# A change to a kernel

A Trainium2 kernel in Tile. Each change is traced through the code before it is run; then its result is given, and at the end why.

## The inputs

From the reference program:

~~~python
D_MODEL = 1024
BATCH = 1
SEQ = 512
DEPTH = 2
HG_HEADS = 4
HG_DIM = 64
HG_WIDTH = HG_HEADS * HG_DIM
HG_CHUNK = 64
ATT_HEADS = 4
ATT_DIM = 64
ATT_WIDTH = ATT_HEADS * ATT_DIM
IDX_HEADS = 8
IDX_DIM = 64
TOPK_MAX = 256
Q_BLOCK = 128
ROPE_THETA = 10000.0
SSM_HEADS = 8
SSM_HEADDIM = 64
SSM_WIDTH = SSM_HEADS * SSM_HEADDIM
SSM_GROUPS = 2
SSM_STATE = 128
SSM_CONV = 4
SSM_CHUNK = 128
CONV_CH = SSM_WIDTH + 2 * SSM_GROUPS * SSM_STATE
MIX_WIDTH = HG_WIDTH + ATT_WIDTH + SSM_WIDTH
IN_SPLITS = (HG_WIDTH, HG_WIDTH, HG_WIDTH, HG_WIDTH,
             ATT_WIDTH, ATT_DIM, ATT_DIM, IDX_HEADS * IDX_DIM, IDX_DIM, IDX_HEADS,
             SSM_WIDTH, CONV_CH, SSM_HEADS)
IN_WIDTH = (4 * HG_WIDTH + ATT_WIDTH + 2 * ATT_DIM + IDX_HEADS * IDX_DIM + IDX_DIM + IDX_HEADS
            + SSM_WIDTH + CONV_CH + SSM_HEADS)
D_FF = 2816
EPS = 1e-6
NEG_BIG = -1e30
kernel_name = "hybrid_hgrn2_dsa_ssd_macaron_adaln"
_drawn_inputs = setup_inputs
def setup_inputs(seed: int = 0) -> dict:
    key = jax.random.key(seed)
    ks = jax.random.split(key, 24)
    f32 = jnp.float32
    def nrm(k, shape, s):
        return jax.random.normal(k, shape, f32) * s
    x = nrm(ks[0], (BATCH, SEQ, D_MODEL), 1.0)
    c = nrm(ks[1], (BATCH, D_MODEL), 1.0)
    w_ada = nrm(ks[2], (DEPTH, D_MODEL, 9 * D_MODEL), 0.5 * D_MODEL ** -0.5)
    b_ada = nrm(ks[3], (DEPTH, 9 * D_MODEL), 0.02)
    norm_g = 1.0 + nrm(ks[4], (DEPTH, 3, D_MODEL), 0.05)
    w_ffn_gu = nrm(ks[5], (DEPTH, 2, D_MODEL, 2 * D_FF), D_MODEL ** -0.5)
    w_ffn_down = nrm(ks[6], (DEPTH, 2, D_FF, D_MODEL), D_FF ** -0.5)
    w_in = nrm(ks[7], (DEPTH, D_MODEL, IN_WIDTH), D_MODEL ** -0.5)
    w_out = nrm(ks[8], (DEPTH, MIX_WIDTH, D_MODEL), MIX_WIDTH ** -0.5)
    lb_logits = nrm(ks[9], (DEPTH, HG_WIDTH), 1.0)
    hg_norm_g = 1.0 + nrm(ks[10], (DEPTH, HG_WIDTH), 0.05)
    idx_k_norm_g = 1.0 + nrm(ks[11], (DEPTH, IDX_DIM), 0.05)
    idx_k_norm_b = nrm(ks[12], (DEPTH, IDX_DIM), 0.01)
    conv_w = nrm(ks[13], (DEPTH, SSM_CONV, CONV_CH), SSM_CONV ** -0.5)
    conv_b = nrm(ks[14], (DEPTH, CONV_CH), 0.01)
    dt0 = jnp.exp(jax.random.uniform(ks[15], (DEPTH, SSM_HEADS), f32, math.log(1e-3), math.log(1e-1)))
    dt_bias = dt0 + jnp.log(-jnp.expm1(-dt0))
    a_log = jnp.log(jax.random.uniform(ks[16], (DEPTH, SSM_HEADS), f32, 1.0, 16.0))
    d_skip = 1.0 + nrm(ks[17], (DEPTH, SSM_HEADS), 0.1)
    ssm_norm_g = 1.0 + nrm(ks[18], (DEPTH, SSM_WIDTH), 0.05)
    final_norm_g = 1.0 + nrm(ks[19], (D_MODEL,), 0.05)
    return {"x": x, "c": c, "w_ada": w_ada, "b_ada": b_ada, "norm_g": norm_g,
            "w_ffn_gu": w_ffn_gu, "w_ffn_down": w_ffn_down, "w_in": w_in, "w_out": w_out,
            "lb_logits": lb_logits, "hg_norm_g": hg_norm_g, "idx_k_norm_g": idx_k_norm_g,
            "idx_k_norm_b": idx_k_norm_b, "conv_w": conv_w, "conv_b": conv_b, "dt_bias": dt_bias,
            "a_log": a_log, "d_skip": d_skip, "ssm_norm_g": ssm_norm_g, "final_norm_g": final_norm_g}
def setup_inputs(seed=0):
    import zlib
    import numpy as np
    out = dict(_drawn_inputs(seed))
    spreads = {}
    factors = {'hg_norm_g': 7.421,
     'idx_k_norm_g': 8.0,
     'idx_k_norm_b': 8.0,
     'conv_b': 8.0,
     'd_skip': 3.173,
     'ssm_norm_g': 3.647}
    for name, (base, spread) in spreads.items():
        noise = np.random.default_rng([zlib.crc32(name.encode()), seed]).standard_normal(out[name].shape)
        drawn = base * np.exp(spread * noise) if base else spread * noise
        out[name] = __import__('jax').numpy.asarray(drawn.astype(out[name].dtype))
    for name, factor in factors.items():
        out[name] = (out[name] * factor).astype(out[name].dtype)
    return out
~~~

## The kernel

This version passes the check below. Parts that the changes do not touch are left out, as marked.

~~~python
import math
from contextlib import ExitStack
import numpy as np
import concourse.bacc as bacc
import concourse.bass as bass
import concourse.tile as tile
from concourse import mybir
from concourse.bass_utils import run_bass_kernel_spmd
F32 = mybir.dt.float32
F32R = mybir.dt.float32r
U8 = mybir.dt.uint8
AF = mybir.ActivationFunctionType
OP = mybir.AluOpType
AX = mybir.AxisListType
P = 128
D = 1024
S = 512
NF = D // P
NB = S // P
DEPTH = 2
DFF = 2816
NJ = DFF // P
EPS = 1e-6
NEG = -1e30
GONE = -3e38
TOPK = 128
IH = 8
AH = 4
SH = 8
WAHEAD = 3000
SEQ = "xwxwxwxxxxx"
WE = (1, 0, 0, 1)
KR = (3, 4)
NA = 8
ZD, ZH, ZQ, ZC, ZG = (0.18, 0.44), (0.0, 0.94), (0.15, 0.38), (0.05, 0.76), (0.73, 0.87)
SLOTS = {"H": 16, "A": 12, "B": 16, "C": 16}
WBUF = 3
NU = 18
DSPLIT = ((0, 6), (6, 11))
LEVELS = (64, 32, 16, 8, 4, 2, 1)
C_PERM, C_UP, C_LOW, C_NEG, C_COSF, C_SINF, C_COST, C_SINT, C_END = 0, 128, 256, 384, 512, 1024, 1536, 1664, 1792
V_BADA, V_NG, V_HGG, V_SSG, V_CW, V_CB, V_DS, V_END = 0, 72, 96, 98, 102, 134, 142, 146
R_KG, R_KB, R_DTB, R_ALOG, R_END = 0, 64, 128, 136, 144
def body(nc, tc, A):
    ctx = ExitStack()
    with ctx:
        pool = lambda name, bufs, **kw: ctx.enter_context(tc.tile_pool(name=name, bufs=bufs, **kw))
        cp = pool("consts", 1)
        wp = pool("weights", 4)
        ap = pool("acts", 1)
        sp = pool("small", 2)
        pm = pool("psmm", 3, space=bass.MemoryType.PSUM)
        pq = pool("pssm", 2, space=bass.MemoryType.PSUM)
        V, ACT, PE, GP = nc.vector, nc.scalar, nc.tensor, nc.gpsimd
        def act(tag, name, dt=F32, shape=(P, S)):
            return ap.tile(list(shape), dt, name=name, tag="act" + tag, bufs=SLOTS[tag])
        def mm(name, shape=(P, S)):
            return pm.tile(list(shape), F32, name=name, tag="mm")
        def sm(name, shape=(P, S)):
            return pq.tile(list(shape), F32, name=name, tag="sm", bufs=3)
        def hm(name, shape=(P, S)):
            return pq.tile(list(shape), F32, name=name, tag="hm", bufs=2)
        def blk(b):
            return slice(b * P, (b + 1) * P)
        with tc.high_priority(0):
            ident = cp.tile([P, P], F32, name="ident")
            nc.sync.dma_start(ident, A["ident"])
            cT = cp.tile([P, NF], F32, name="cT")
            nc.sync.dma_start(cT, A["cT"])
            vec = [cp.tile([P, V_END], F32, name=f"vec{l}") for l in range(DEPTH)]
            nc.sync.dma_start(vec[0], A["vecs"][0])
            X = []
            for f in range(NF):
                t = cp.tile([P, S], F32, name=f"x{f}")
                nc.sync.dma_start(t, A["xT"][:, f, :])
                X.append(t)
        cst = cp.tile([P, C_END], F32, name="cst")
        perm = cst[:, C_PERM:C_PERM + P]
        upm = cst[:, C_UP:C_UP + P]
        lowm = cst[:, C_LOW:C_LOW + P]
        negm = cst[:, C_NEG:C_NEG + P]
        cosF = cst[:, C_COSF:C_COSF + S]
        sinF = cst[:, C_SINF:C_SINF + S]
        cosT = cst[:, C_COST:C_COST + P].rearrange("p (b i) -> p b i", b=NB)
        sinT = cst[:, C_SINT:C_SINT + P].rearrange("p (b i) -> p b i", b=NB)
        fng = cp.tile([P, NF], F32, name="fng")
        masks = cp.tile([P, len(LEVELS), NB * 64], U8, name="masks")
        lbl = cp.tile([P, DEPTH, 2], F32, name="lbl")
        rows = [cp.tile([P, R_END], F32, name=f"rows{l}") for l in range(DEPTH)]
        def late_constants():
            nc.sync.dma_start(cst, A["cst"])
            nc.sync.dma_start(vec[1], A["vecs"][1])
            nc.sync.dma_start(fng, A["fng"])
            nc.sync.dma_start(lbl, A["lbl"])
            for l in range(DEPTH):
                nc.sync.dma_start(rows[l], A["rows"][l])
        ones = cp.tile([P, P], F32, name="ones")
        V.memset(ones, 1.0)
        mhalf = cp.tile([P, 16], F32, name="mhalf")
        V.memset(mhalf, -0.5)
        cond = cp.tile([P, NF], F32, name="cond")
        with tc.high_priority(0):
            ACT.activation(cond, cT, AF.Silu)
            crow = cp.tile([P, 2, S], F32, name="crow")
            for h in range(2):
# ... lines 106 to 109 left out
        lbs = cp.tile([P, DEPTH, 2, 2], F32, name="lbs")
        def lower_bounds():
            w = cp.tile([P, 4, 2], F32, name="lbw")
            e0, e1, t0 = w[:, 0], w[:, 1], w[:, 2]
            V.tensor_tensor(t0, lbl[:, 0], lbl[:, 1], op=OP.max)
            V.tensor_tensor(e0, lbl[:, 0], t0, op=OP.subtract)
            V.tensor_tensor(e1, lbl[:, 1], t0, op=OP.subtract)
# ... lines 117 to 126 left out
        mod = [cp.tile([P, NU, 4], F32, name=f"mod{l}") for l in range(DEPTH)]
        gsc = [cp.tile([P, 3, NF], F32, name=f"gsc{l}") for l in range(DEPTH)]
        gate_of = lambda l, i, f: mod[l][:, i * 6 + 4 + f // 4, f % 4:f % 4 + 1]
        shift_of = lambda l, i, f: mod[l][:, i * 6 + f // 2, 2 * (f % 2) + 1:2 * (f % 2) + 2]
        def ada(l, u, first=False):
            part = sp.tile([P, 4, 2], F32, name="adap", bufs=3)
            for q in range(8):
# ... lines 134 to 140 left out
                if first and q % 4 == 3:
                    ada_fin(l, u, part, (c - 1, c + 1))
                    yield
            if not first:
                ada_fin(l, u, part, (0, 4))
        def ada_fin(l, u, part, cs):
# ... lines 147 to 158 left out
        def ada_side(items):
            for it in items:
                if it:
                    for _ in ada(*it):
                        pass
                yield
        HS = S // 2
        half = lambda th: slice(th * HS, (th + 1) * HS)
        ssq_t = {}
        def sumsq(f, eng=GP):
            if f == 0:
                ssq_t["t"] = act("A" if eng is V else "C", "ssq")
                ACT.activation(ssq_t["t"], X[f], AF.Square)
                return
            sq = act("A" if eng is V else "C", "sq")
            ACT.activation(sq, X[f], AF.Square)
            (eng if f < NF - 1 else V).tensor_add(ssq_t["t"], ssq_t["t"], sq)
        def update(f, ps, gate, nxt, done):
            V.scalar_tensor_tensor(X[f], ps, gate, X[f], op0=OP.mult, op1=OP.add)
            if done:
                sumsq(f)
            if nxt:
                xsplit(*nxt, f)
        def rstd(bs, tag):
            n = len(bs)
            ps = tag("msps", (P, n))
            for i, b in enumerate(bs):
                PE.matmul(ps[:, i:i + 1], ssq_t["t"][:, blk(b)], ones[:, 0:1], start=True, stop=True)
            rs = sp.tile([P, n], F32, name="rs")
            V.tensor_scalar(rs, ps, 1.0 / D, EPS, op0=OP.mult, op1=OP.add)
            GP.tensor_tensor(rs, rs, mhalf[:, :n], op=OP.pow)
            return rs
        def spread_rows(rs, tag):
            n = rs.shape[-1]
            rb = tag("rsb", (P, n * P))
            for i in range(n):
                PE.transpose(rb[:, blk(i)], rs[:, i:i + 1].to_broadcast([P, P]), ident)
            return rb
        def first_tiles():
            hh = [act("H", "hhi", F32R) for f in range(NF)]
            hl = [act("H", "hlo", F32R) for f in range(NF)]
            return hh, hl
        ahead = []
        def xsplit(l, i, f):
            hi, lo = act("H", "xhi", F32R), act("H", "xlo", F32R)
            g = gsc[l][:, i, f:f + 1]
            ACT.activation(hi, X[f], AF.Copy, scale=g)
            V.scalar_tensor_tensor(lo, X[f], g, hi.bitcast(F32), op0=OP.mult, op1=OP.subtract)
            ahead.append((hi, lo))
        def lead(l, i, ws, ps):
            ts = []
            with tc.high_priority(WAHEAD):
                for wh, wl, raw in ws:
                    t = act("A", "shw", shape=(P, P))
                    V.tensor_scalar(t, raw[:, blk(0)], shift_of(l, i, 0), None, op0=OP.mult)
                    for q in range(1, NF):
# ... lines 215 to 229 left out
            sb = sp.tile([P, 2], F32, name="sb")
# ... lines 231 to 246 left out
        def weights(src, n, keep=False):
            with tc.high_priority(max(0, min(WAHEAD, tc.cur_priority - floor[0]))):
                raw = wp.tile([P, n], F32, name="wraw", tag="wraw")
                nc.sync.dma_start(raw, src)
                hi = wp.tile([P, n], F32R, name="whi", tag="whi", bufs=WBUF)
                lo = wp.tile([P, n], F32R, name="wlo", tag="wlo", bufs=WBUF)
                ACT.activation(hi, raw, AF.Copy)
                V.tensor_sub(lo, raw, hi.bitcast(F32))
            return (hi, lo, raw) if keep else (hi, lo)
        def mm3(ps, wh, wl, xh, xl, first, last):
            PE.matmul(ps, wh, xh, start=first, stop=False)
            PE.matmul(ps, wh, xl, start=False, stop=False)
            PE.matmul(ps, wl, xh, start=False, stop=last)
        floor = [0, None]
        def begin(pre):
            with tc.high_priority(0):
# ... lines 263 to 268 left out
                W = {}
                def product(k, j):
                    b = blk(k % 4)
                    for (wh, wl), ps in zip(W[j], pre[j]):
                        mm3(ps, wh[k // 4][:, b], wl[k // 4][:, b], hh[k], hl[k], k == 0, k == NF - 1)
                units = [ada(0, u, True) for u in range(4)]
                k = 0
                for step in SEQ:
                    if step == "x":
                        next(units[k // 2], None)
                        t = act("B", "ht")
                        GP.tensor_mul(t, X[k], rb)
# ... lines 281 to 287 left out
                    else:
                        j = len(W)
                        pre[j] = mm("pg"), sm("pu")
                        W[j] = [first_weights(A["wgu"][0, 0, j, g], WE[j], j > 1) for g in range(2)]
# ... lines 292 to 295 left out
        def first_weights(src, eng, big):
            raw = wp.tile([P, 1024], F32, name="wraw", tag="wraw")
            nc.sync.dma_start(raw, src)
            hi, lo = [], []
            if big:
                h = wp.tile([P, 1024], F32R, name="whi", tag="whi", bufs=WBUF)
                t = wp.tile([P, 1024], F32R, name="wlo", tag="wlo", bufs=WBUF)
# ... lines 303 to 310 left out
        def ffn(l, w, side, nxt):
# ... lines 312 to 316 left out
            else:
                pre[0] = mm("pg"), sm("pu")
                hh, hl, sb, rb = lead(l, i, [weights(A["wgu"][l, w, 0, g], 1024, True) for g in range(2)], pre[0])
            for hf in range(2):
                ah, al = [], []
                for jj in range(n):
# ... lines 323 to 325 left out
                    else:
                        pg, pu = mm("pg"), sm("pu")
                        with tc.issue_after(floor[1]):
                            wg, wu = [weights(A["wgu"][l, w, j, g], 1024) for g in range(2)]
                        for (wh, wl), ps in ((wg, pg), (wu, pu)):
                            for k in range(NF):
                                mm3(ps, wh[:, blk(k)], wl[:, blk(k)], hh[k], hl[k], k == 0, k == NF - 1)
                    a = act("C", "a")
                    if j == 0 and (l or i):
                        u = act("C", "u")
                        V.tensor_mul(a, pg, rb)
                        V.tensor_mul(u, pu, rb)
                        ACT.activation(a, a, AF.Silu, bias=sb[:, 0:1])
                        V.scalar_tensor_tensor(a, u, sb[:, 1:2], a, op0=OP.add, op1=OP.mult)
                    else:
                        ACT.activation(a, pg, AF.Silu)
                        V.tensor_mul(a, a, pu)
                    hi, lo = act("A", "ahi", F32R), act("B", "alo", F32R)
# ... lines 344 to 347 left out
                    if l == 0 and i == 0 and j == 0:
                        with tc.issue_after(floor[1]):
                            late_constants()
                    next(side, None)
                for f in range(NF):
                    pd = mm("pd")
                    ws = [weights(A["wdn"][l, w, hf, f, :, j0 * P:j1 * P], (j1 - j0) * P) for j0, j1 in DSPLIT]
                    for (wh, wl), (j0, j1) in zip(ws, DSPLIT):
                        for j in range(j0, j1):
                            mm3(pd, wh[:, blk(j - j0)], wl[:, blk(j - j0)], ah[j], al[j], j == 0, j == n - 1)
                    update(f, pd, gate_of(l, i, f), nxt if hf else None, hf)
                    next(side, None)
        def bc(t, n, m):
            return t[:, :, None].to_broadcast([P, n, m])
        def mixer(l, nxt):
            iqp = [mm("pf") for _ in range(2)]
            hh, hl, sb, rb = lead(l, 1, [weights(A["winF"][l, 2 + c], 1024, True) for c in range(2)], iqp)
            vc, rw = vec[l], rows[l]
            def fm(c):
                wh, wl = weights(A["winF"][l, c], 1024)
                ps = mm("pf")
                for k in range(NF):
                    mm3(ps, wh[:, blk(k)], wl[:, blk(k)], hh[k], hl[k], k == 0, k == NF - 1)
                return ps
            def tm_group(name, n, kc):
                pp = [mm("pt", (P, 2, n)) for _ in range(2)]
                ps = [pp[b // 2][:, b % 2] for b in range(NB)]
                ws = [weights(A[name][l, q], kc * n) for q in range(NF // kc)]
                for kk in range(NF):
                    wh, wl = ws[kk // kc]
                    k = kk % kc
                    wk = slice(k * n, (k + 1) * n)
                    for b in range(NB):
                        o = ps[b]
                        first = kk == 0 and b % 2 == 0
                        last = kk == NF - 1 and b % 2 == 1
                        g = dict(skip_group_check=True)
                        PE.matmul(o, hh[kk][:, blk(b)], wh[:, wk], start=first, stop=False, **g)
                        PE.matmul(o, hl[kk][:, blk(b)], wh[:, wk], start=False, stop=False, **g)
                        PE.matmul(o, hh[kk][:, blk(b)], wl[:, wk], start=False, stop=last, **g)
                return ps
            def rope_fm(ps, c=None):
                raw = act("A", "rraw")
                if c is None:
                    ACT.activation(raw, ps, AF.Copy)
                else:
# ... lines 394 to 403 left out
            iqr = [rope_fm(iqp[c], c) for c in range(2)]
            kx = act("A", "kx", shape=(P, 2, NB, 64))
            av = sp.tile([P, NB, 64], F32, name="av", bufs=1)
            iw = sp.tile([P, NB, IH], F32, name="iw", bufs=1)
            dtr = sp.tile([P, NB, SH], F32, name="dtr", bufs=1)
# ... lines 409 to 416 left out
            mean = sp.tile([P, NB], F32, name="lnm")
# ... lines 418 to 420 left out
            lsq = sp.tile([P, NB, 64], F32, name="lsq", bufs=1)
            ACT.activation(lsq, ik, AF.Square)
            var = sp.tile([P, NB], F32, name="lnv")
# ... lines 424 to 429 left out
            t1 = sp.tile([P, NB, 32], F32, name="rt1")
            kT = []
            for w in (1, 0):
                kr = act("A", "kr", shape=(P, NB, 2, 64))
                x1, x2 = kx[:, w, :, 0:32], kx[:, w, :, 32:64]
                o1, o2 = kr[:, :, 0, 0:32], kr[:, :, 0, 32:64]
# ... lines 436 to 451 left out
            def topk():
                for j in range(1, NB):
                    n = (j + 1) * P
                    acc = act("A", "iacc")
                    for h in range(IH):
                        pl = sm("ipl")
                        ph = slice((h % 2) * 64, (h % 2) * 64 + 64)
                        PE.matmul(pl[:, :n], iqr[h // 2][ph, blk(j)], ikT[ph, :n], start=True, stop=True)
                        rl = act("A", "irl")
                        ACT.activation(rl[:, :n], pl[:, :n], AF.Relu)
                        w = iw[:, j, h:h + 1]
                        if h == 0:
                            V.tensor_scalar(acc[:, :n], rl[:, :n], w, None, op0=OP.mult)
                        else:
                            V.scalar_tensor_tensor(acc[:, :n], rl[:, :n], w, acc[:, :n], op0=OP.mult, op1=OP.add)
                    V.tensor_tensor(acc[:, blk(j)], acc[:, blk(j)], negm, op=OP.add)
                    selb[j] = acc
                yield
                for j in range(1, NB):
                    n = (j + 1) * P
                    acc = selb[j]
                    m8 = sp.tile([P, 8], F32, name="m8")
                    for r in range(TOPK // 8):
                        V.max(m8, acc[:, :n])
                        V.match_replace(acc[:, :n], m8, acc[:, :n], GONE)
                        if r % 4 == 3:
                            yield
                    V.tensor_scalar(acc[:, :n], acc[:, :n], -2e38, NEG, op0=OP.is_gt, op1=OP.mult)
                    V.tensor_tensor(acc[:, blk(j)], acc[:, blk(j)], negm, op=OP.min)
            Yhg = [None, None]
            xbc, sg, sz = [], [], []
            aqr = []
            def queries():
                for c in range(2):
                    aqr.append(rope_fm(fm(c)))
                    yield
            def conv():
                for f in range(NF):
                    ps = fm(10 + f)
                    raw, t = act("C", "xraw"), act("C", "xbc")
                    cw = lambda i: vc[:, V_CW + i * 8 + f:V_CW + i * 8 + f + 1]
                    ACT.activation(raw, ps, AF.Copy)
                    ACT.activation(t, raw, AF.Identity, scale=cw(3), bias=vc[:, V_CB + f:V_CB + f + 1])
                    for s_ in range(1, 4):
                        V.scalar_tensor_tensor(t[:, s_:], raw[:, :S - s_], cw(3 - s_), t[:, s_:],
                                               op0=OP.mult, op1=OP.add)
                    ACT.activation(t, t, AF.Silu)
                    xbc.append(t)
                    yield
            def gates():
                pG = tm_group("winG", 256, 4)
                sg[:] = [act("C", "sg", shape=(P, 2, 256)) for _ in range(2)]
                for b in range(NB):
                    ACT.activation(sg[b // 2][:, b % 2], pG[b], AF.Silu)
                yield
                sz[:] = [act("C", "sz") for _ in range(NB)]
                for half in range(2):
                    pC = tm_group(f"winC{half}", 256, 4)
                    for b in range(NB):
                        ACT.activation(sz[b][:, half * 256:half * 256 + 256], pC[b], AF.Silu)
                    yield
            vv = []
            def hgrn():
                pH = tm_group("winV", 256, 4)
                vv[:] = [act("B", "vv", shape=(P, 2, 256)) for _ in range(2)]
                for b in range(NB):
                    ACT.activation(vv[b // 2][:, b % 2], pH[b], AF.Copy)
                yield
                kf, lf = [], []
                for f in range(2):
                    ps = fm(6 + f)
                    k_, l_ = act("B", "kf"), act("B", "lf")
                    ACT.activation(l_, ps, AF.Sigmoid)
                    ACT.activation(k_, ps, AF.Sigmoid, scale=-1.0)
                    ub = lbs[:, l, 1, f:f + 1]
                    V.tensor_scalar(l_, l_, ub, lbs[:, l, 0, f:f + 1], op0=OP.mult, op1=OP.add)
                    V.tensor_scalar(l_, l_, 1e-30, None, op0=OP.max)
                    ACT.activation(k_, k_, AF.Copy, scale=ub)
                    kf.append(k_)
                    lf.append(l_)
                for f in range(2):
                    ACT.activation(lf[f], lf[f], AF.Ln)
                yield
                q = []
                for f in range(2):
# ... lines 537 to 541 left out
                for f in range(2):
# ... lines 543 to 545 left out
                    bf.append(u)
                Asc = [[act("B", "asc", shape=(P, NB, P)) for _ in range(2)] for _ in range(2)]
                for par in range(2):
                    for f in range(2):
# ... lines 550 to 553 left out
                        V.tensor_tensor(Asc[par][f], ps, ident[:, None, :].to_broadcast([P, NB, P]), op=OP.mult)
                yield
                for li, m in enumerate(LEVELS):
                    g = S // (2 * m)
# ... lines 558 to 569 left out
                    for par in range(2):
                        ph = slice(par * 64, par * 64 + 64)
                        for f in range(2):
# ... lines 573 to 576 left out
                            V.copy_predicated(v4(Asc[par][f].rearrange("p b t -> p (b t)"))[:, :, 1],
                                              masks[:, li].rearrange("p (g m) -> p g m", m=m), v4(ps)[:, :, 1])
                    yield
                kd = [act("B", "kd", shape=(P, NB, P)) for _ in range(2)]
                for f in range(2):
                    e = act("B", "lev")
# ... lines 583 to 591 left out
                    GP.tensor_tensor(q[f], q[f], bf[f], op=OP.mult)
                yield
                St = [None, None]
                hss = sp.tile([P, NB, 4], F32, name="hss")
                for i in range(2):
                    Yhg[i] = act("B", "yhg", shape=(P, 2, 256))
                for b in range(NB):
                    po = hm("hpo", (P, 2, P))
# ... lines 600 to 608 left out
                    if b < NB - 1:
                        for f in range(2):
                            pk = hm("hps", (P, P))
                            PE.matmul(pk, kd[f][:, b], vb[:, blk(f)], start=True, stop=True)
                            sn = sp.tile([P, P], F32, name="hst", bufs=4)
# ... lines 614 to 625 left out
                    sq = sp.tile([P, 4, 64], F32, name="hsq")
                    ACT.activation(sq, o.rearrange("p (h v) -> p h v", h=4), AF.Square)
                    V.tensor_reduce(hss[:, b], sq, axis=AX.X, op=OP.add)
                yield
                hs2 = hss.rearrange("p b h -> p (b h)")
                V.tensor_scalar(hs2, hs2, 1.0 / 64, EPS, op0=OP.mult, op1=OP.add)
                GP.tensor_tensor(hs2, hs2, mhalf, op=OP.pow)
                for b in range(NB):
                    o3 = Yhg[b // 2][:, b % 2].rearrange("p (h v) -> p h v", h=4)
                    V.tensor_tensor(o3, o3, bc(hss[:, b], 4, 64), op=OP.mult)
            def zipped(*gens):
                todo = [[t0, (t1 - t0) / n, g] for g, n, t0, t1 in gens]
                while todo:
                    e = min(todo, key=lambda e: e[0])
                    e[0] += e[1]
                    if next(e[2], e) is e:
                        todo.remove(e)
            Yatt = [act("A", "yatt", shape=(P, 2, 256)) for _ in range(2)]
            def attend(j):
                n = (j + 1) * P
                po = sm("apo", (P, AH, 64))
                rsum = sp.tile([P, AH], F32, name="rsum")
                for h in range(AH):
                    ph = slice((h % 2) * 64, (h % 2) * 64 + 64)
                    pl = sm("apl")
                    PE.matmul(pl[:, :n], aqr[h // 2][ph, blk(j)], akT[ph, :n], start=True, stop=True)
                    pe = act("A", "pexp")
                    mx = sp.tile([P, 1], F32, name="amx", bufs=4)
                    bias = negm if j == 0 else selb[j][:, :n]
                    V.tensor_tensor_reduce(pe[:, :n], pl[:, :n], bias, 1.0, GONE, op0=OP.add, op1=OP.max,
                                           accum_out=mx)
                    V.tensor_scalar(mx, mx, -0.125, None, op0=OP.mult)
                    ACT.activation(pe[:, :n], pe[:, :n], AF.Exp, scale=0.125, bias=mx,
                                   accum_out=rsum[:, h:h + 1])
                    pt = sm("apt")
                    for s_ in range(j + 1):
                        PE.transpose(pt[:, blk(s_)], pe[:, blk(s_)], ident)
                    pT = act("A", "pT")
                    ACT.activation(pT[:, :n], pt[:, :n], AF.Copy)
                    for s_ in range(j + 1):
                        PE.matmul(po[:, h], pT[:, blk(s_)], av[:, s_], start=s_ == 0, stop=s_ == j)
                V.reciprocal(rsum, rsum)
                V.tensor_tensor(Yatt[j // 2][:, j % 2].rearrange("p (h v) -> p h v", h=AH), po,
                                bc(rsum, AH, 64), op=OP.mult)
            def attends():
                for j in range(NB):
                    attend(j)
                    yield
            def dsa():
                yield from topk()
                yield from attends()
            zipped((dsa(), 17, *ZD), (hgrn(), 12, *ZH), (queries(), 2, *ZQ), (conv(), 8, *ZC), (gates(), 3, *ZG))
            Yss = []
            def ssd():
                NH = NB * SH
                fl = lambda t: t.rearrange("p b h -> p (b h)")
                dt = sp.tile([P, NB, SH], F32, name="dt", bufs=1)
                V.tensor_tensor(dtr, dtr, rw[:, None, R_DTB:R_DTB + SH].to_broadcast([P, NB, SH]), op=OP.add)
                u1 = sp.tile([P, NB, SH], F32, name="spu", bufs=1)
                u2 = sp.tile([P, NB, SH], F32, name="spv", bufs=1)
                u3 = sp.tile([P, NB, SH], F32, name="spw", bufs=1)
                V.tensor_scalar(u1, dtr, 0.0, None, op0=OP.max)
                V.scalar_tensor_tensor(fl(u2), fl(u1), -2.0, fl(dtr), op0=OP.mult, op1=OP.add)
                ACT.activation(u2, u2, AF.Exp)
                V.tensor_scalar(u3, u2, 2.0, None, op0=OP.add)
                V.reciprocal(u3, u3)
# ... lines 692 to 697 left out
                V.tensor_mul(dt, dt, u2)
                V.scalar_tensor_tensor(fl(dt), fl(dt), 2.0, fl(u1), op0=OP.mult, op1=OP.add)
                am = sp.tile([P, SH], F32, name="am")
                ACT.activation(am, rw[:, R_ALOG:R_ALOG + SH], AF.Exp)
                da = sp.tile([P, NB, SH], F32, name="da", bufs=1)
                V.tensor_tensor(da, dt, am[:, None, :].to_broadcast([P, NB, SH]), op=OP.mult)
                V.tensor_scalar(da, da, -1.0, None, op0=OP.mult)
                pa = mm("pacs", (P, 3, NH))
                for i, m_ in enumerate((upm, lowm, ones)):
                    PE.matmul(pa[:, i], m_, fl(da), start=True, stop=True)
                acs = sp.tile([P, NB, SH], F32, name="acs", bufs=1)
                dec = sp.tile([P, 3, NB, SH], F32, name="dec", bufs=1)
                V.tensor_copy(fl(acs), pa[:, 0])
                ACT.activation(dec.rearrange("p i b h -> p i (b h)"), pa, AF.Exp)
                dsd = act("H", "dsd", shape=(P, 4, P))
                for f in range(4):
                    GP.tensor_scalar(dsd[:, f], ident, vc[:, V_DS + f:V_DS + f + 1], None, op0=OP.mult)
                prev = None
                sss = sp.tile([P, NB, 2], F32, name="sss")
                for b in range(NB):
                    yield
                    px = mm("pxs")
                    for f in range(4):
                        PE.transpose(px[:, blk(f)], xbc[f][:, blk(b)], ident)
                    xdt = act("H", "xdt", shape=(P, SH, 64))
                    V.tensor_tensor(xdt, px.rearrange("p (h v) -> p h v", h=SH), bc(dt[:, b], SH, 64), op=OP.mult)
                    pcb = mm("pcb", (P, 2, P))
                    for g in range(2):
                        PE.matmul(pcb[:, g], xbc[4 + g][:, blk(b)], xbc[6 + g][:, blk(b)], start=True, stop=True)
                    cbm = sp.tile([P, 2, P], F32, name="cbm")
                    V.tensor_tensor(cbm, pcb, upm[:, None, :].to_broadcast([P, 2, P]), op=OP.mult)
                    mts = []
                    for g in range(2):
                        pr = mm("prow", (P, 4, P))
                        mt = act("H", "mt", shape=(P, 4, P))
                        for r in range(4):
                            h = g * 4 + r
                            PE.transpose(pr[:, r], acs[:, b, h:h + 1].to_broadcast([P, P]), ident)
                        for r in range(4):
                            h = g * 4 + r
                            ACT.activation(mt[:, r], pr[:, r], AF.Relu, scale=-1.0, bias=acs[:, b, h:h + 1])
                        ACT.activation(mt, mt, AF.Exp, scale=-1.0)
                        V.tensor_tensor(mt, mt, cbm[:, g, None, :].to_broadcast([P, 4, P]), op=OP.mult)
                        mts.append(mt)
                    py = mm("pyd")
                    for f in range(4):
                        PE.matmul(py[:, blk(f)], xbc[f][:, blk(b)], dsd[:, f], start=True, stop=False,
                                  skip_group_check=True)
                        for h in (2 * f, 2 * f + 1):
                            PE.matmul(py[:, h * 64:(h + 1) * 64], mts[h // 4][:, h % 4], xdt[:, h], start=False,
                                      stop=True, skip_group_check=True)
                    if b:
                        yb = act("H", "yss")
                        pf = mm("pyo")
                        for g in range(2):
                            PE.matmul(pf[:, g * 256:(g + 1) * 256], xbc[6 + g][:, blk(b)],
                                      prev[:, g * 4:g * 4 + 4], start=True, stop=True)
                        y3 = yb.rearrange("p (h v) -> p h v", h=SH)
                        V.tensor_tensor(y3, pf.rearrange("p (h v) -> p h v", h=SH), bc(dec[:, 0, b], SH, 64), op=OP.mult)
                        V.tensor_add(yb, yb, py)
                        V.tensor_mul(sz[b], sz[b], yb)
                        yb = sz[b]
                    else:
                        yb = sz[b]
                        V.tensor_mul(yb, py, sz[b])
                    Yss.append(yb)
                    for g in range(2):
                        sq = sp.tile([P, 256], F32, name="ssq", bufs=1)
                        ACT.activation(sq, yb[:, g * 256:(g + 1) * 256], AF.Square, accum_out=sss[:, b, g:g + 1])
                    if b < NB - 1:
                        GP.tensor_tensor(xdt, xdt, bc(dec[:, 1, b], SH, 64), op=OP.mult)
                        pbt = mm("pbt", (P, 2, P))
                        for g in range(2):
                            PE.transpose(pbt[:, g], xbc[4 + g][:, blk(b)], ident)
                        bt = sp.tile([P, 2, P], F32, name="bt")
                        ACT.activation(bt, pbt, AF.Copy)
                        pst = mm("pst", (P, SH, 64))
                        for g in range(2):
                            PE.matmul(pst[:, g * 4:g * 4 + 4], bt[:, g], xdt[:, g * 4:g * 4 + 4], start=True, stop=True)
                        nx = act("H", "prev", shape=(P, SH, 64))
                        if b == 0:
                            ACT.activation(nx, pst, AF.Copy)
                        else:
                            GP.tensor_tensor(nx, prev, bc(dec[:, 2, b], SH, 64), op=OP.mult)
                            V.tensor_add(nx, nx, pst)
                        prev = nx
                ss2 = sss.rearrange("p b g -> p (b g)")
                V.tensor_scalar(ss2, ss2, 1.0 / 256, EPS, op0=OP.mult, op1=OP.add)
                GP.tensor_tensor(ss2, ss2, mhalf[:, :2 * NB], op=OP.pow)
                for b in range(NB):
                    for g in range(2):
                        yg = Yss[b][:, g * 256:(g + 1) * 256]
                        V.tensor_scalar(yg, yg, sss[:, b, g:g + 1], None, op0=OP.mult)
            for i in range(2):
                V.tensor_tensor(Yhg[i], Yhg[i], sg[i], op=OP.mult)
            zipped((ssd(), 1, 0, 1))
            def ycols(f, b):
                if f >= 4:
                    return Yss[b][:, blk(f - 4)]
                return (Yhg if f < 2 else Yatt)[b // 2][:, b % 2, blk(f % 2)]
            yh, yl = {}, {}
            def ysplit(f, tag):
                ps = hm("pyt")
                for b in range(NB):
                    PE.transpose(ps[:, blk(b)], ycols(f, b), ident)
                hi, lo = act(tag, "yhi", F32R), act(tag, "ylo", F32R)
                if f in (2, 3):
                    ACT.activation(hi, ps, AF.Copy)
                    V.tensor_sub(lo, ps, hi.bitcast(F32))
                else:
# ... lines 808 to 812 left out
            def project(last):
                order = (4, 5, 6, 7) if last else (0, 1, 2, 3)
                for f in range(NF):
                    if f % 2 == 0:
                        wh, wl = weights(A["wout"][l, last, f // 2], 1024)
                    ps = mm("po") if last else hm("po")
                    for i, k in enumerate(order):
                        w = blk(f % 2 * 4 + i)
                        mm3(ps, wh[:, w], wl[:, w], yh[k], yl[k], i == 0, i == 3)
                    update(f, ps, gate_of(l, 1, f), nxt if last else None, last)
# ... lines 823 to 828 left out
        U = lambda l, *r: [(l, u) for u in r]
# ... lines 830 to 835 left out
        for l in range(DEPTH):
            ffn(l, 0, ada_side(sides.get((l, 0), [])), (l, 1))
            if l == 0:
                with tc.high_priority(WAHEAD):
                    for h in range(2):
                        mraw = wp.tile([P, 4, NB * 64], F32, name="mraw", tag="wraw")
                        n = min(4, len(LEVELS) - 4 * h)
                        nc.sync.dma_start(mraw[:, :n], A["masks"][:, 4 * h:4 * h + n])
                        V.tensor_copy(masks[:, 4 * h:4 * h + n], mraw[:, :n])
                lower_bounds()
            mixer(l, (l, 2))
            ffn(l, 1, ada_side(sides.get((l, 1), [])), None if l == DEPTH - 1 else (l + 1, 0))
        for th in range(2):
            rb = spread_rows(rstd((2 * th, 2 * th + 1), sm), sm)
            for f in range(NF):
                t = act("C", "fin", shape=(P, HS))
                V.scalar_tensor_tensor(t, X[f][:, half(th)], fng[:, f:f + 1], rb, op0=OP.mult, op1=OP.mult)
                nc.sync.dma_start(A["out"][:, f, half(th)], t)
def constants():
    i = np.arange(P)
    inv = (1.0 / (np.float32(10000.0) ** (np.arange(0, 64, 2, dtype=np.float32) / np.float32(64)))).astype(np.float32)
    ang = np.arange(S, dtype=np.float32)[:, None] * inv[None, :]
    cos, sin = np.cos(ang).astype(np.float32), np.sin(ang).astype(np.float32)
    cst = np.zeros((P, C_END), np.float32)
    rot = np.where(i % 64 < 32, i + 32, i - 32)
    cst[rot, C_PERM + i] = 1.0
    cst[:, C_UP:C_UP + P] = i[:, None] <= i[None, :]
    cst[:, C_LOW:C_LOW + P] = i[:, None] > i[None, :]
    cst[:, C_NEG:C_NEG + P] = np.where(i[None, :] > i[:, None], NEG, 0.0)
    cst[:, C_COSF:C_COSF + S] = cos.T[i % 32]
    cst[:, C_SINF:C_SINF + S] = sin.T[i % 32] * np.where(i % 64 < 32, -1.0, 1.0)[:, None]
    cst[:, C_COST:C_COST + P] = cos.reshape(NB, P, 32).transpose(1, 0, 2).reshape(P, P)
    cst[:, C_SINT:C_SINT + P] = sin.reshape(NB, P, 32).transpose(1, 0, 2).reshape(P, P)
    masks = np.zeros((P, len(LEVELS), NB * 64), np.float32)
    for li, m in enumerate(LEVELS):
        t = i.reshape(-1, 2, m)[:, 1].reshape(-1)[None, :]
        s = i[:, None]
        masks[:, li] = np.tile((s // (2 * m) == t // (2 * m)) & (s % (2 * m) < m), (1, NB))
    return cst, masks
def lay_out(x, c, w_ada, b_ada, norm_g, w_ffn_gu, w_ffn_down, w_in, w_out, lb_logits, hg_norm_g,
            idx_k_norm_g, idx_k_norm_b, conv_w, conv_b, dt_bias, a_log, d_skip, ssm_norm_g, final_norm_g):
    C = np.ascontiguousarray
    fm = lambda v: v.reshape(-1, P).T
    I = {}
# ... lines 880 to 890 left out
    for l in range(DEPTH):
        vecs.append(np.concatenate(
            [ba[l], fm(norm_g[l].reshape(-1)), fm(hg_norm_g[l]), fm(ssm_norm_g[l]),
             fm(conv_w[l].reshape(-1)), fm(conv_b[l]), fm(np.repeat(d_skip[l], 64))], axis=1))
        rows.append(np.broadcast_to(np.concatenate([idx_k_norm_g[l], idx_k_norm_b[l], dt_bias[l], a_log[l]]),
                                    (P, R_END)))
    I["vecs"] = C(np.stack(vecs))
    I["rows"] = C(np.stack(rows))
    I["lbl"] = C(lb_logits.reshape(DEPTH, 2, P).transpose(2, 0, 1))
    I["fng"] = C(fm(final_norm_g))
    I["wgu"] = C(w_ffn_gu.reshape(DEPTH, 2, NF, P, 2, NJ, P).transpose(0, 1, 5, 4, 3, 2, 6)
                 .reshape(DEPTH, 2, NJ, 2, P, 1024))
    I["wdn"] = C(w_ffn_down.reshape(DEPTH, 2, 2, NJ // 2, P, NF, P).transpose(0, 1, 2, 5, 4, 3, 6)
                 .reshape(DEPTH, 2, 2, NF, P, NJ // 2 * P))
    hq, hf, hi, hg, aq, ak, av, iq, ik, iw, sz, sxbc, sdt = np.split(
        w_in, [256, 512, 768, 1024, 1280, 1344, 1408, 1920, 1984, 1992, 2504, 3528], axis=2)
    F = np.concatenate([aq, iq, hf, hq, sxbc], axis=2)
    I["winF"] = C(F.reshape(DEPTH, NF, P, 18, P).transpose(0, 3, 2, 1, 4).reshape(DEPTH, 18, P, 1024))
    def tm(parts, kc):
        w = np.concatenate(parts, axis=2)
        n = w.shape[2]
        return C(w.reshape(DEPTH, NF // kc, kc, P, n).transpose(0, 1, 3, 2, 4).reshape(DEPTH, NF // kc, P, kc * n))
    I["winV"] = tm([hi], 4)
    I["winB"] = tm([ak, av, ik, iw, sdt], 4)
    I["winG"] = tm([hg], 4)
    I["winC0"] = tm([sz[:, :, :256]], 4)
    I["winC1"] = tm([sz[:, :, 256:]], 4)
    I["wout"] = C(w_out.reshape(DEPTH, 2, 4, P, 4, 2, P).transpose(0, 1, 4, 3, 5, 2, 6).reshape(DEPTH, 2, 4, P, 1024))
    I["cst"], I["masks"] = constants()
    I["ident"] = np.eye(P, dtype=np.float32)
    return I
def build(I):
    nc = bacc.Bacc("TRN2", target_bir_lowering=False, num_devices=1)
    A = {k: nc.dram_tensor(k, v.shape, mybir.dt.from_np(v.dtype), kind="ExternalInput").ap() for k, v in I.items()}
    A["out"] = nc.dram_tensor("out", (P, NF, S), F32, kind="ExternalOutput").ap()
    with tile.TileContext(nc, schedule_with_timeline_sim=True) as tc:
        body(nc, tc, A)
    if not nc.is_finalized():
        nc.finalize()
    return nc
def kernel(**inputs):
    I = lay_out(**{k: np.asarray(v) for k, v in inputs.items()})
    nc = build(I)
    r = run_bass_kernel_spmd(nc, [I], core_ids=[0])
    out = r.results[0]["out"]
    return np.ascontiguousarray(out.transpose(1, 0, 2).reshape(D, S).T)[None]
~~~

## The check

Each version is built for the chip and then run in the instruction-level simulator with its race detector on. The run must end, and the outputs must be finite and agree with the reference within bounds. A version can fail by a data race, a semaphore race, a deadlock, NaN or inf, wrong values, a read of memory that it has not written, or a refusal by the build. The simulator fills memory that was never written with NaN and refuses most reads of bytes that still belong to an earlier tile. Tile gives a tile its slot at its first write; tiles of one tag take their slots in the order in which the code first writes them, while other ready work may be reordered; a deadlock over slots is found when the kernel is built. The race detector takes semaphore waits and drains, with what follows from them, as order. Queue order serves between TensorE's matmuls and transposes, except in the row-tile case below; on another engine it does not order a compute instruction's write after an earlier compute instruction's read, whatever the distance. It also counts as data races, when nothing orders them, two engines on one PSUM bank and 32-partition quadrant, reads included; two matmuls from different row tiles of one tiling mode into one bank and quadrant; and two Pool instructions in which different Q7 cores both read or both write the same 16 partitions, the cores being counted from each operand's start partition. A wait on an engine's compute instruction covers its earlier compute instructions. Most reads of SBUF or PSUM bytes last written under another tensor's name are refused, padding included.

## Change 1, to the kernel above

~~~diff
--- before.py
+++ after.py
@@ -33,12 +33,14 @@
 KR = (3, 4)
 NA = 8
 ZD, ZH, ZQ, ZC, ZG = (0.18, 0.44), (0.0, 0.94), (0.15, 0.38), (0.05, 0.76), (0.73, 0.87)
-SLOTS = {"H": 16, "A": 12, "B": 16, "C": 16}
+ZS = (0.75, 1.0)
+WRAW = 3
+SLOTS = {"H": 16, "A": 12, "B": 16, "C": 14, "D": 6}
 WBUF = 3
 NU = 18
 DSPLIT = ((0, 6), (6, 11))
 LEVELS = (64, 32, 16, 8, 4, 2, 1)
-C_PERM, C_UP, C_LOW, C_NEG, C_COSF, C_SINF, C_COST, C_SINT, C_END = 0, 128, 256, 384, 512, 1024, 1536, 1664, 1792
+C_UP, C_LOW, C_NEG, C_COSF, C_SINF, C_COST, C_SINT, C_END = 0, 128, 256, 384, 896, 1408, 1536, 1664
 V_BADA, V_NG, V_HGG, V_SSG, V_CW, V_CB, V_DS, V_END = 0, 72, 96, 98, 102, 134, 142, 146
 R_KG, R_KB, R_DTB, R_ALOG, R_END = 0, 64, 128, 136, 144
 def body(nc, tc, A):
@@ -46,7 +48,7 @@
     with ctx:
         pool = lambda name, bufs, **kw: ctx.enter_context(tc.tile_pool(name=name, bufs=bufs, **kw))
         cp = pool("consts", 1)
-        wp = pool("weights", 4)
+        wp = pool("weights", WRAW)
         ap = pool("acts", 1)
         sp = pool("small", 2)
         pm = pool("psmm", 3, space=bass.MemoryType.PSUM)
@@ -75,7 +77,6 @@
                 nc.sync.dma_start(t, A["xT"][:, f, :])
                 X.append(t)
         cst = cp.tile([P, C_END], F32, name="cst")
-        perm = cst[:, C_PERM:C_PERM + P]
         upm = cst[:, C_UP:C_UP + P]
         lowm = cst[:, C_LOW:C_LOW + P]
         negm = cst[:, C_NEG:C_NEG + P]
@@ -504,11 +505,13 @@
                 for b in range(NB):
                     ACT.activation(sg[b // 2][:, b % 2], pG[b], AF.Silu)
                 yield
-                sz[:] = [act("C", "sz") for _ in range(NB)]
+                zs = [act("C", "sz") for _ in range(NB)]
                 for half in range(2):
                     pC = tm_group(f"winC{half}", 256, 4)
                     for b in range(NB):
-                        ACT.activation(sz[b][:, half * 256:half * 256 + 256], pC[b], AF.Silu)
+                        ACT.activation(zs[b][:, half * 256:half * 256 + 256], pC[b], AF.Silu)
+                    if half:
+                        sz.extend(zs)
                     yield
             vv = []
             def hgrn():
@@ -638,8 +641,11 @@
                 while todo:
                     e = min(todo, key=lambda e: e[0])
                     e[0] += e[1]
-                    if next(e[2], e) is e:
+                    r = next(e[2], e)
+                    if r is e:
                         todo.remove(e)
+                    elif r == "wait":
+                        e[0] = max(e[0], min(t[0] for t in todo if t is not e) + 1e-6)
             Yatt = [act("A", "yatt", shape=(P, 2, 256)) for _ in range(2)]
             def attend(j):
                 n = (j + 1) * P
@@ -674,7 +680,6 @@
             def dsa():
                 yield from topk()
                 yield from attends()
-            zipped((dsa(), 17, *ZD), (hgrn(), 12, *ZH), (queries(), 2, *ZQ), (conv(), 8, *ZC), (gates(), 3, *ZG))
             Yss = []
             def ssd():
                 NH = NB * SH
@@ -709,17 +714,19 @@
                 dec = sp.tile([P, 3, NB, SH], F32, name="dec", bufs=1)
                 V.tensor_copy(fl(acs), pa[:, 0])
                 ACT.activation(dec.rearrange("p i b h -> p i (b h)"), pa, AF.Exp)
-                dsd = act("H", "dsd", shape=(P, 4, P))
+                dsd = act("D", "dsd", shape=(P, 4, P))
                 for f in range(4):
                     GP.tensor_scalar(dsd[:, f], ident, vc[:, V_DS + f:V_DS + f + 1], None, op0=OP.mult)
                 prev = None
                 sss = sp.tile([P, NB, 2], F32, name="sss")
+                while len(xbc) < NF:
+                    yield "wait"
                 for b in range(NB):
                     yield
                     px = mm("pxs")
                     for f in range(4):
                         PE.transpose(px[:, blk(f)], xbc[f][:, blk(b)], ident)
-                    xdt = act("H", "xdt", shape=(P, SH, 64))
+                    xdt = act("D", "xdt", shape=(P, SH, 64))
                     V.tensor_tensor(xdt, px.rearrange("p (h v) -> p h v", h=SH), bc(dt[:, b], SH, 64), op=OP.mult)
                     pcb = mm("pcb", (P, 2, P))
                     for g in range(2):
@@ -729,7 +736,7 @@
                     mts = []
                     for g in range(2):
                         pr = mm("prow", (P, 4, P))
-                        mt = act("H", "mt", shape=(P, 4, P))
+                        mt = act("D", "mt", shape=(P, 4, P))
                         for r in range(4):
                             h = g * 4 + r
                             PE.transpose(pr[:, r], acs[:, b, h:h + 1].to_broadcast([P, P]), ident)
@@ -746,8 +753,10 @@
                         for h in (2 * f, 2 * f + 1):
                             PE.matmul(py[:, h * 64:(h + 1) * 64], mts[h // 4][:, h % 4], xdt[:, h], start=False,
                                       stop=True, skip_group_check=True)
+                    while len(sz) < NB:
+                        yield "wait"
                     if b:
-                        yb = act("H", "yss")
+                        yb = act("D", "yss")
                         pf = mm("pyo")
                         for g in range(2):
                             PE.matmul(pf[:, g * 256:(g + 1) * 256], xbc[6 + g][:, blk(b)],
@@ -774,7 +783,7 @@
                         pst = mm("pst", (P, SH, 64))
                         for g in range(2):
                             PE.matmul(pst[:, g * 4:g * 4 + 4], bt[:, g], xdt[:, g * 4:g * 4 + 4], start=True, stop=True)
-                        nx = act("H", "prev", shape=(P, SH, 64))
+                        nx = act("D", "prev", shape=(P, SH, 64))
                         if b == 0:
                             ACT.activation(nx, pst, AF.Copy)
                         else:
@@ -788,9 +797,10 @@
                     for g in range(2):
                         yg = Yss[b][:, g * 256:(g + 1) * 256]
                         V.tensor_scalar(yg, yg, sss[:, b, g:g + 1], None, op0=OP.mult)
+            zipped((dsa(), 17, *ZD), (hgrn(), 12, *ZH), (queries(), 2, *ZQ), (conv(), 8, *ZC), (gates(), 3, *ZG),
+                   (ssd(), 5, *ZS))
             for i in range(2):
                 V.tensor_tensor(Yhg[i], Yhg[i], sg[i], op=OP.mult)
-            zipped((ssd(), 1, 0, 1))
             def ycols(f, b):
                 if f >= 4:
                     return Yss[b][:, blk(f - 4)]
@@ -857,8 +867,6 @@
     ang = np.arange(S, dtype=np.float32)[:, None] * inv[None, :]
     cos, sin = np.cos(ang).astype(np.float32), np.sin(ang).astype(np.float32)
     cst = np.zeros((P, C_END), np.float32)
-    rot = np.where(i % 64 < 32, i + 32, i - 32)
-    cst[rot, C_PERM + i] = 1.0
     cst[:, C_UP:C_UP + P] = i[:, None] <= i[None, :]
     cst[:, C_LOW:C_LOW + P] = i[:, None] > i[None, :]
     cst[:, C_NEG:C_NEG + P] = np.where(i[None, :] > i[:, None], NEG, 0.0)
~~~

### Trace

1. The hunks in order.
- Constants: `ZS` and `WRAW = 3` are new. Tag C drops from 16 to 14 slots, tag D gains 6, and the `cst` columns shrink from 1792 to 1664.
- `wp` gets `WRAW` buffers, which only `wraw` inherits.
- The `perm` slice goes.
- `gates` fills a local `zs` and extends `sz` after the second half.
- `zipped` handles the value `"wait"`.
- The first `zipped(...)` call goes.
- In `ssd`, `dsd`, `xdt`, `mt`, `yss` and `prev` move from tag H to D, and two wait loops appear.
- A merged `zipped` call with `(ssd(), 5, *ZS)` now precedes the `Yhg` multiplication.
- `constants` drops the permutation.

2. Offsets in `cst`. The new starts are 0, 128, 256, 384, 896, 1408, 1536 and 1664. The widths are 128, 128, 128, 512, 512, 128 and 128, each reaching the next start. `constants()` writes through the same names, and `build` takes the DRAM shape from the array, so the DMA of `cst` matches. No printed line reads `perm`. The body of `rope_fm` is partly left out, so a use there cannot be tested.

3. Is `xbc` complete when `ssd` reads it? `conv` runs at 0.05, 0.139, 0.228, 0.316, 0.405, 0.494, 0.583 and 0.671, appending once per trip. `ssd` starts at 0.75, so `while len(xbc) < NF` falls through. `ssd` stops at the plain `yield` with b=0 and its next time is 0.80.

4. Is `sz` complete? `gates` runs at 0.73 (`sg`), 0.777 (half 0) and 0.823 (half 1, then `sz.extend(zs)`). At 0.80 `ssd` writes `py`, finds `sz` empty and yields `"wait"`. Its time is already 0.85, and the `max` keeps at least that. At 0.85 `sz` has four entries. `min(...)` over the others is never empty here, because `gates` is still listed. The ordinary yields return `None`, so `r == "wait"` is false for them.

5. Can `py` block the group that it waits for? `py` holds one of the three `mm` banks from 0.80 to 0.85. Half 1 of `gates` takes two, `pp = [mm("pt", (P, 2, n)) for _ in range(2)]`, which makes three. Those are freed by the `ACT.activation(zs[b]...` reads, which do not need `py`. `attend` uses `sm` and the printed state loop of `hgrn` uses `hm`. No cycle appears over banks.

6. Tag D by hand.
- b=0: `dsd`, `xdt`, `mt`, `mt`, `prev` make five.
- b=1, at `yss`: `dsd`, the old `prev`, `xdt`, two `mt` and `yss` make six. `nx` then needs a seventh, but both `mt` tiles are last read by the `py` matmuls, which precede it in the code and need nothing later, so one of their slots frees.
- b=2 repeats b=1. b=3 makes no `nx`.

Six slots suffice.

7. Tag C by hand. At the end of `conv` eight `xbc` tiles live and the last `xraw` is released. `sg` adds two and `zs` four, which is exactly 14. `sumsq` in `project(last)` comes after `xbc` is dead. The tag arguments given to `ysplit` are left out.

8. Weights with three `wraw` slots. `lead` keeps two raw tiles until its `shw` products, and each other raw of `weights` dies after `ACT.activation(hi, raw...)` and `V.tensor_sub`. `tm_group` needs two. Three are enough.

9. New overlap of engines. Some Pool instructions of `ssd` (of `GP.tensor_scalar(dsd...`, `GP.tensor_tensor(xdt...`, `GP.tensor_tensor(nx...`) now sit between those of `hgrn`. All the printed ones start at partition 0 on 128 partitions, so each Q7 core keeps its own 16. Their operands are SBUF tiles. Tile supplies the waits, and each PSUM tile has its own bank.

10. Space. D adds 6 × 2048 = 12288 bytes per partition. C returns 4096, `wraw` 4096 and `cst` 512. The net growth is 3584, so the total has to be formed.
- Acts: 16+12+16+14+6 = 64 slots × 2048 = 131072.
- Weights: 3 × 4096 for each of `wraw`, `whi` and `wlo` = 36864.
- Constants, padded to 32 bytes: `ident` 512, `cT` 32, `vec` 2 × 608, X 16384, `cst` 6656, `fng` 32, `masks` 1792, `lbl` 32, `rows` 1152, `ones` 512, `mhalf` 64, `cond` 32, `crow` 4096, `lbs` 32, `lbw` 32, `mod` 576, `gsc` 192. Sum 33344.
- Small pool, large entries: `av` 1024, `lsq` 1024, `rt1` 1024, `hst` 2048, `hsq` 2048, `cbm` 2048, `ssq` 1024, `bt` 2048. Sum 12288.
- Small pool, the rest: `adap` 96; `rs`, `sb`, `lnm`, `lnv`, `m8`, `rsum`, `am` and `sss` 64 each; `iw`, `dtr`, `hss`, `amx`, `dt`, `spu`, `spv`, `spw`, `da` and `acs` 128 each; `dec` 384. Sum 2272, so the pool holds 14560.

The total is 131072 + 36864 + 33344 + 14560 = 215840, before any tile in the omitted lines.

11. The limit. The Trainium skill's SBUF page gives 224 KiB active per partition less a 16 KiB DMA-descriptor scratch, about 208 KiB usable. That is 212992 bytes. The version before sums to 215840 − 3584 = 212256, which is 736 under, agreeing with its passing. The version after is 2848 over. All pools are entered on one `ExitStack` and stay open together, so no pool can reuse another's bytes. Sharing between the two small tiles assigned to `sq` would recover at most 1024, still too little.

12. Weighing. The generator handshakes, the six D slots, the fourteen C slots and the three `mm` banks all close on printed lines. The riskiest new access is `py` held across `yield "wait"`, and two free banks for `pp` close it. What remains is space: the new tag costs more than the three trims return. The page's limit is approximate and the trims look like a deliberate fit, so some doubt stays. The forecast is that the build finds no room for the pools, before anything runs.

Verdict before the run: the build refuses it (chance of passing: 42 in 100).

### Result

The version was refused by the build.

~~~text
ValueError: Not enough space for pool "small" with 14.21875 kb per partition, max_allocated=0 in MemoryType.SB. There was 11.28125 kb per partition left
  Pool allocated at kernel.py:49
  line 941, in kernel: nc = build(I)
  line 935, in build: body(nc, tc, A)
  line 48, in body: with ctx:
~~~

## Trying a fix

Steps 10 and 11 found this fault: pool "small" needs 14.21875 kb, step 10's 14560 bytes, but 11.28125 kb, 11552 bytes, is left. A repair must return 3008 bytes. Single buffers for `hsq`, `cbm` and `bt` return 3072; their whole lifetimes are printed.

~~~diff
--- before.py
+++ after.py
@@ -627,5 +627,5 @@
                     o = Yhg[b // 2][:, b % 2]
                     ACT.activation(o, po.rearrange("p f c -> p (f c)"), AF.Copy)
-                    sq = sp.tile([P, 4, 64], F32, name="hsq")
+                    sq = sp.tile([P, 4, 64], F32, name="hsq", bufs=1)
                     ACT.activation(sq, o.rearrange("p (h v) -> p h v", h=4), AF.Square)
                     V.tensor_reduce(hss[:, b], sq, axis=AX.X, op=OP.add)
@@ -732,5 +732,5 @@
                     for g in range(2):
                         PE.matmul(pcb[:, g], xbc[4 + g][:, blk(b)], xbc[6 + g][:, blk(b)], start=True, stop=True)
-                    cbm = sp.tile([P, 2, P], F32, name="cbm")
+                    cbm = sp.tile([P, 2, P], F32, name="cbm", bufs=1)
                     V.tensor_tensor(cbm, pcb, upm[:, None, :].to_broadcast([P, 2, P]), op=OP.mult)
                     mts = []
@@ -779,5 +779,5 @@
                         for g in range(2):
                             PE.transpose(pbt[:, g], xbc[4 + g][:, blk(b)], ident)
-                        bt = sp.tile([P, 2, P], F32, name="bt")
+                        bt = sp.tile([P, 2, P], F32, name="bt", bufs=1)
                         ACT.activation(bt, pbt, AF.Copy)
                         pst = mm("pst", (P, SH, 64))
~~~

The pool falls to 11488 bytes and fits with 64 to spare. Each of the three tiles has its last read before its successor's first write in code order, so one buffer cannot deadlock, and Tile supplies the reuse waits. The remaining risk is a fault that the refusal hid: slot pressure on tag C, or a Pool race between `ssd` and left-out `hgrn` lines. The forecast is a pass. Chance of passing: 80 in 100.

The patched version passed the check.

The run confirms that the pools fit with 11488 bytes in `small`, and the check found no second fault in the patched version; nothing was run on a chip. The patch cures the fault for the check and keeps the whole change. It gives up the second buffer of `hsq`, `cbm` and `bt`, so one block's tile waits for the last read of the previous block's. Only 64 bytes stay spare.

## Why change 1 failed

The rule is that all SBUF pools open together must fit in one partition's bytes; the single `ExitStack` in `body` keeps all of them open together, and the Trainium skill's SBUF page gives the size. Before the change no tag D existed, and 576 bytes were spare against a net growth of 3584. `small` is only the pool that the message names: the change added no tile to it.

On a chip. The build refuses this version, so no program exists and nothing reaches a chip.

The trace in hindsight. Steps 10 and 11 decided it, and step 10's total for `small` is exact.

Step 11 is false in two numbers: "736 under" is 576, and "2848 over" is 3008. The gap of 160 bytes therefore lies outside `small`, in tiles on left-out lines of the other pools or in the limit, which step 11 took as about 208 KiB; the printed lines do not say which.

The refusal came as `body` left its `with`, after all its lines had been traced, so a left-out use of `perm`, which step 2 could not test, would have shown first. The pass of the patched version bears out that the handshakes, the fourteen C slots, the six D slots and the three `mm` banks of steps 3 to 7 suffice.

To carry over. When a change adds a tag of slots and trims others to pay for it, total the bytes per partition before and after: here 12288 bytes of D slots stood against 8704 returned, with 576 spare.
